# A change to a kernel

A Trainium2 kernel in raw Bass. Each change is traced through the code before it is run; then its result is given, and at the end why.

## The inputs

From the reference program:

~~~python
D_MODEL = 1024
BATCH = 1
SEQ = 256
DEPTH = 2
GRID_W = 64
CTX_LEN = 256
N_MIXERS = 2
N_A_LAYERS = (DEPTH + 1) // 2
N_B_LAYERS = DEPTH // 2
D_FF = 2816
N_MOD = 9
EPS = 1e-6
ROPE_BASE = 10000.0
Q_BLOCK = 128
NEG_INF = -1e30
A_HEADS = 8
A_HEAD_DIM = 64
A_V_DIM = 2 * A_HEAD_DIM
A_QKV_COLS = 3 * A_HEADS * A_V_DIM
A_WIDTH = A_HEADS * A_V_DIM
B_Q_HEADS = 16
B_KV_HEADS = 4
B_HEAD_DIM = 64
B_GROUP = B_Q_HEADS // B_KV_HEADS
B_QKV_COLS = (B_Q_HEADS + 2 * B_KV_HEADS) * B_HEAD_DIM
B_WIDTH = B_Q_HEADS * B_HEAD_DIM
WINDOW = 128
BAND_BLOCK = 128
DEPTH_2 = 1
N_HEADS_DIL = 6
N_HEADS_MOBA = 6
N_HEADS_MEM = 4
N_HEADS_MIX = N_HEADS_DIL + N_HEADS_MOBA + N_HEADS_MEM
HEAD_DIM = D_MODEL // N_HEADS_MIX
W_DIL = N_HEADS_DIL * HEAD_DIM
W_MOBA = N_HEADS_MOBA * HEAD_DIM
W_MEM = N_HEADS_MEM * HEAD_DIM
MIX_WIDTH = W_DIL + W_MOBA + W_MEM
IN_WIDTH = 3 * W_DIL + 3 * W_MOBA + W_MEM
DIL_CONFIGS = ((128, 1), (512, 4), (2048, 16))
MOBA_BLOCK = 256
MOBA_TOPK = 3
def setup_inputs(seed=0):
    out = dict(first_inputs(seed))
    for name, value in second_inputs(seed + 1).items():
        if name != "x":
            out[name + "_2"] = value
    return out
def setup_inputs(seed=0):
    import zlib
    import numpy as np
    out = dict(_drawn_inputs(seed))
    spreads = {}
    factors = {'a_q_gain': 2.822,
     'a_k_gain': 2.705,
     'b_q_gain': 7.103,
     'b_k_gain': 7.031,
     'b_sink': 8.0,
     'qg_dil_2': 5.651,
     'kg_dil_2': 5.344,
     'qg_moba_2': 5.583,
     'kg_moba_2': 5.316,
     'qg_mem_2': 4.609,
     'kg_mem_2': 4.853,
     'g_memtok_2': 3.481,
     'og_dil_2': 15.614,
     'og_moba_2': 15.169,
     'og_mem_2': 20.372,
     'g_ffn_2': 11.875}
    for name, (base, spread) in spreads.items():
        noise = np.random.default_rng([zlib.crc32(name.encode()), seed]).standard_normal(out[name].shape)
        drawn = base * np.exp(spread * noise) if base else spread * noise
        out[name] = jnp.asarray(drawn.astype(out[name].dtype))
    for name, factor in factors.items():
        out[name] = (out[name] * factor).astype(out[name].dtype)
    return out
~~~

## The kernel

This version passes the check below. Parts that the changes do not touch are left out, as marked.

~~~python
from contextlib import ExitStack
import concourse.bass as bass
from concourse import mybir
F32 = mybir.dt.float32
F32R = mybir.dt.float32r
U32 = mybir.dt.uint32
ACT = mybir.ActivationFunctionType
ALU = mybir.AluOpType
AX_X = mybir.AxisListType.X
P = 128
D = 1024
KC = D // P
NT = 256
HALVES = 2
FC = 22
WO_T = 3
R = 4
AHEAD = 3
HEAD = 64
EPS = 1e-6
NEG = -1.0e30
SCALE = HEAD ** -0.5
# ... lines 23 to 32 left out
BATCH_MAX = 10
SIDE_ADDS = 4 * ADA_TILES
C_AT = 2 * (BATCH_MAX - 1)
# ... lines 36 to 40 left out
ROUTE_CHUNKS = 44
# ... lines 42 to 49 stand in the diff
_at = 0
# ... lines 51 to 57 left out
def stream_plan():
    at, first = 0, {}
# ... lines 60 to 65 left out
        first[name] = at
# ... lines 67 to 70 left out
    at, got = len(ADA_ORDER), {}
# ... lines 72 to 77 left out
HOSTED = hosted_groups()
def ring_plan():
    at, first = 0, {}
# ... lines 81 to 86 left out
        first[name] = at
        at += n
    return first, at
RING, N_RING = ring_plan()
# ... lines 91 to 98 left out
def program(nc, w_stream, x_in, mem_in, small_in, const_in, rope_in, fan_in, mask_in, bias_in, sub_in, gelu_dram, out):
    with ExitStack() as ctx:
        def sb(name, shape, at, dt=F32):
            return nc.alloc_sbuf_tensor_at(name, shape, dt, offset=at)
        def sem(name):
            return ctx.enter_context(nc.semaphore(name))
        KB = 1024
# ... lines 106 to 109 left out
        X = sb("X", [P, HALVES, KC, NT], base + 48 * KB)
# ... lines 111 to 113 left out
        arena = base + 96 * KB
        scratch = arena + 88 * KB
# ... lines 116 to 121 left out
        Kc = sb("Kc", [P, KC, NT], arena + 8 * KB)
        Vc = sb("Vc", [P, 2, D], arena + 16 * KB)
# ... lines 124 to 130 stand in the diff
        S = sb("S", [P, 2, PEER_ROWS, P], arena + 8 * KB)
        cand = sb("cand", [P, 2, 8, 256], arena + 24 * KB)
# ... lines 133 to 143 left out
        stage_raw = sb("stage_raw", [P, 2, 512], scratch)
        stage_sq = sb("stage_sq", [P, 2, 512], scratch + 4 * KB)
        stage_rs = sb("stage_rs", [P, 2, 512], scratch + 8 * KB)
# ... lines 147 to 156 left out
        ident, ones, ones_head, rot = (consts[:, n, :] for n in range(4))
        small = sb("small", [P, N_SMALL], scratch + 22 * KB)
        mod = sb("mod", [P, 2, ADA_CHUNKS, 2], scratch + 24 * KB + 64)
        tiny = sb("tiny", [P, 64], scratch + 25 * KB + 192)
# ... lines 161 to 182 left out
        bank = [ctx.enter_context(nc.psum_tensor(f"bank{n}", [P, 512], F32)) for n in range(8)]
# ... lines 184 to 186 left out
        turned = sem("turned")
# ... lines 188 to 196 left out
        sq_ready = sem("sq_ready")
# ... lines 198 to 213 left out
        rs_ready = sem("rs_ready")
        mem_root = sem("mem_root")
        z_ready = sem("z_ready")
        y_ready = sem("y_ready")
# ... lines 218 to 225 left out
        table_loaded = sem("table_loaded")
# ... lines 227 to 232 left out
        def of(stage, name):
            key = f"{stage}_{name}"
            if key not in stage_sems:
                stage_sems[key] = sem(key)
            return stage_sems[key]
# ... lines 238 to 244 left out
        def width(halves):
            return NT * len(halves)
# ... lines 247 to 257 left out
        for name, halves, groups, src, (scale, shift), summed in (
                ("pre0", "LC", whole, x_src("LC"), modulated(0, 0, 1), False),
                ("mix_a", "LC", whole, x_src("LC"), modulated(0, 3, 4), True),
                ("post0", "LC", whole, x_src("LC"), modulated(0, 6, 7), True),
                ("pre1", "LC", whole, x_src("LC"), modulated(1, 0, 1), True),
                ("mix_b", "LC", whole, x_src("LC"), modulated(1, 3, 4), True),
# ... lines 264 to 325 left out
        PROJ = {
            "qkv_a": tile_list(("n", 8, "LC", "a_q", True, "Q"), ("n", 8, "LC", "a_k", True, "K"),
                               ("v", 8, "LC", None, False, "V")),
            "qkv_b": tile_list(("n", 2, "LC", "b_k", True, "K2"), ("v", 2, "LC", None, False, "V"),
                               ("n", 8, "L", "b_q", True, "Q")),
            "proj_c": tile_list(("n", 2, "C", "mem_k", False, "K6"), ("v", 2, "C", None, False, "V6"),
# ... lines 332 to 342 left out
        LAG = 2
# ... lines 344 to 354 left out
        def ada_group(pair, u):
            groups = HOSTED[pair]
            return groups[u // 2] if u < 2 * len(groups) else None
        def batch_after(pair, u, k):
            return pair in HOSTED and u - k == (ada_end if pair == "pair_a" else 2 * len(HOSTED[pair]) - 1)
        def after_ada(pair):
            return [RING["out_a"] + n for n in range(AHEAD)] if pair == "pair_a" else []
        def ada_half(u):
# ... lines 363 to 368 stand in the diff
        def selector(n):
# ... lines 370 to 379 left out
        def wi_steps(engine, f, step, unrolled=False):
            n, last = hosts(f), FC // 2
# ... lines 382 to 397 left out
        def unit_keys(pair, q):
            if pair == "pair_a":
                return (0, 512) if q < 2 else (NT, 512)
# ... lines 401 to 406 stand in the diff
            for to, src in ((small[:, :], small_in), (consts[:, :, :], const_in)):
                sp.dma_start(to, src).then_inc(in_loaded, 16)
# ... lines 409 to 483 left out
        def _(act):
# ... lines 485 to 499 left out
            def batch_out(host):
                if host[:2] == "wi":
                    act.wait_ge(part_summed, groups_before(int(host[2:]) + 1))
                else:
                    act.wait_ge(tile_used, ada_first(HOSTED[host][-1]) + ADA_TILES)
                nc.scalar.activation(batch_rows(host), STRIPS[host][:, :], ACT.Copy).then_inc(rows_ready, 1)
# ... lines 506 to 510 left out
            def root_of(to, src, bias):
                link(nc.scalar.activation(to, src, ACT.Ln, bias=bias))
                return nc.scalar.activation(to, to, ACT.Exp, scale=-0.5)
# ... lines 514 to 516 left out
                def root(half):
                    g = "LC".index(half)
                    act.wait_ge(x_sums_ready, sums_before(u) + g + 1)
                    root_of(stage_rs[:, g, 0:NT], sums_bank(half)[:, half_cols(half)], tiny[:, 0:1]).then_inc(rs_ready, 1)
# ... lines 521 to 555 left out
                def root(g):
                    if g >= 2:
                        act.wait_ge(z_ready, n["chunk_at"] + n["groups"][g - 2][0][-1] + 1)
                    root_of(stage_rs[:, g % 2, 0:width(hv)], bank[g][:, 0:width(hv)], tiny[:, 0:1]).then_inc(rs_ready, 1)
# ... lines 560 to 602 left out
            def ffn(f, halves, update):
# ... lines 604 to 610 left out
                def chunks(i, side, done):
# ... lines 612 to 623 left out
                    if f == 0 and isinstance(i, int) and i == 0:
# ... lines 625 to 627 left out
                        link(nc.scalar.activation(tiny[:, 8:9], tiny[:, 0:1], ACT.Silu))
                wi_steps(act, f, chunks)
# ... lines 630 to 636 stand in the diff
                    if tiles[k]["kind"] != "n":
                        return
                    y, w = tiles[k]["y"], width(tiles[k]["halves"])
# ... lines 640 to 650 stand in the diff
                        if old["kind"] == "n":
                            act.wait_ge(of(stage, "y_ready"), old["y"])
# ... lines 653 to 655 left out
                    ins.then_inc(of(stage, "evac_ready"), 1)
                    if t["kind"] == "n":
                        y = t["y"]
                        if y > 2:
# ... lines 660 to 668 stand in the diff
                    lo, hi = unit_keys("pair_a", q)
# ... lines 670 to 677 left out
                def copies(u):
# ... lines 679 to 686 left out
                def o_out(p):
                    act.wait_ge(of("pair_a", "pv_ready"), p + 1)
                    if p >= 2:
                        act.wait_ge(of("pair_a", "o_summed"), p - 1)
                    nc.scalar.activation(stage_sq[:, p % 2, :], value_bank("pair_a", p)[:, :], ACT.Square, scale=P ** -0.5
                                         ).then_inc(of("pair_a", "o_sq"), 1)
                    nc.scalar.activation(Q[:, p, :], value_bank("pair_a", p)[:, :], ACT.Copy
                                         ).then_inc(of("pair_a", "o_ready"), 1)
                def root(n, heads):
                    act.wait_ge(of("pair_a", "var_ready"), n + 1)
                    part = o_root[:, heads[0]:heads[-1] + 1, :]
                    root_of(part, part, tiny[:, 1:2]).then_inc(of("pair_a", "root_ready"), 1)
# ... lines 699 to 702 left out
                last = len(units_a)
# ... lines 704 to 721 left out
                    high(c)
# ... lines 723 to 729 stand in the diff
                    p, q = units[u]
                    lo, hi = unit_keys(pair, q)
                    n = hi - lo
                    act.wait_ge(of(pair, "max_ready"), u + 1)
# ... lines 734 to 740 stand in the diff
                        ins = nc.scalar.activation(tiny[:, 36 + 2 * (u % 3):38 + 2 * (u % 3)],
                                                   tiny[:, 28 + 2 * (u % 2):30 + 2 * (u % 2)], ACT.Exp)
                    ins.then_inc(of(pair, "p_ready"), 1)
                def copies(u):
# ... lines 745 to 756 left out
                def o_out(p):
                    act.wait_ge(of(pair, "pv_ready"), p + 1)
                    if pair == "pair_b":
                        nc.scalar.activation(H[:, 0, 0, p, :], value_bank(pair, p)[:, 0:NT], ACT.Copy
                                             ).then_inc(of(pair, "o_ready"), 1)
# ... lines 762 to 778 stand in the diff
                if halves == "LC":
# ... lines 780 to 793 left out
            nc.scalar.activation(tiny[:, 4:6], tiny[:, 2:4], ACT.Exp).then_inc(lam_ready, 1)
# ... lines 795 to 808 left out
            def load_rope():
                act.wait_ge(x_done, update_done(0))
                act.dma_start(rope[:, :, :], rope_in).then_inc(table_loaded, 16)
            def load_rope_mask():
                act.wait_ge(x_done, update_done(3))
                act.dma_start(rope[:, :, :], rope_in).then_inc(table_loaded, 16)
                act.dma_start(mask[:, :, :], mask_in).then_inc(table_loaded, 16)
# ... lines 816 to 822 left out
            ffn(1, "LC", 2)
# ... lines 824 to 831 stand in the diff
            ffn(3, "L", 5)
            act.wait_ge(x_done, update_done(5))
# ... lines 834 to 841 stand in the diff
            act.dma_start(sub[:, :, :], sub_in).then_inc(table_loaded, 16)
# ... lines 843 to 850 left out
            def early(i, q, first=False, at=0):
                split(t0 + at + q + AHEAD, i, R)
                gelu_out(i, q, first, at)
# ... lines 854 to 868 left out
            nc.scalar.activation(best_v[:, :, :, :], best_v[:, :, :, :], ACT.Exp).then_inc(of("peer", "exp_ready"), 1)
# ... lines 870 to 947 left out
        def _(dve):
# ... lines 949 to 953 left out
            def split(t, i=0, per=0):
                if isinstance(i, int):
                    t, per = t + per * i, 0
                    if t >= N_RING or is_ada(t):
                        return
                s = t % R
                dve.wait_ge(hi_ready, split_at(t) + 1 + per * i)
                nc.vector.tensor_tensor(w_lo[:, s, :], raw[:, s, :], w_hi[:, s, :].bitcast(F32), ALU.subtract
                                        ).then_inc(lo_ready, 1)
            def batch_store(host):
                groups = HOSTED[host]
                n = len(groups)
                dve.wait_ge(turned, BATCH[host] + 1)
                to, added = modulation(groups[0], n)
                src = STRIPS[host][:, 0:8 * n].rearrange("p (j n v) -> p n j v", j=4, v=2)
                nc.vector.tensor_tensor(to, src, added[:, :, :, None].to_broadcast([P, n, 4, 2]), ALU.add
                                        ).then_inc(mod_stored, 1)
# ... lines 971 to 983 left out
                def low(c):
                    dve.wait_ge(hh_ready, n["chunk_at"] + c + 1)
                    y = z_buf(c)
                    if n["shift"] is not None:
                        dve.wait_ge(y_ready, n["shifted_at"] + c + 1)
                        y = stage_y[:, c % 2, :]
                    nc.vector.tensor_tensor(h_ap(1, c, hv), cols(y, hv), h_ap(0, c, hv).bitcast(F32), ALU.subtract
                                            ).then_inc(hl_ready, 1)
# ... lines 992 to 998 left out
                            ins = nc.vector.scalar_tensor_tensor(out=cols(z_buf(c), hv), in0=n["src"](c),
                                                                 scalar=n["scale"](c, 0), in1=cols(rs, hv),
                                                                 op0=ALU.mult, op1=ALU.mult)
                        else:
                            ins = nc.vector.tensor_tensor(cols(z_buf(c), hv), n["src"](c), cols(rs, hv), ALU.mult)
# ... lines 1004 to 1020 left out
                def low(step):
                    half, c = step // KC, step % KC
                    dve.wait_ge(hh_ready, n["chunk_at"] + step + 1)
                    dve.wait_ge(y_ready, n["shifted_at"] + step + 1)
                    nc.vector.tensor_tensor(H[:, half, 1, c, :], stage_y[:, c % 2, half_cols("LC"[half])],
                                            H[:, half, 0, c, :].bitcast(F32), ALU.subtract).then_inc(hl_ready, 1)
# ... lines 1027 to 1077 left out
            def ffn(f, layer, which, halves, up):
# ... lines 1079 to 1136 left out
                if f == 2:
# ... lines 1138 to 1144 stand in the diff
                    to, c, w = t["to"], t["c"], width(t["halves"])
                    if stage == "proj_c":
# ... lines 1147 to 1149 left out
                def scaled(k):
# ... lines 1151 to 1155 left out
                    dve.wait_ge(of(stage, "rs_ready"), y)
                    to = stage_y[:, y % 2, 0:w] if t["rope"] else dest(t)
                    nc.vector.scalar_tensor_tensor(out=to, in0=stage_raw[:, k % 2, 0:w], scalar=sm(t["gain"]), in1=rs,
                                                   op0=ALU.mult, op1=ALU.mult).then_inc(of(stage, "y_ready"), 1)
                def second(k):
# ... lines 1161 to 1167 left out
                    src = bank[4 + z % 2][:, 0:w]
# ... lines 1169 to 1174 left out
                    else:
                        if z > 1:
                            dve.wait_ge(of(stage, "z_ready"), z - 1)
                        dve.wait_ge(of(stage, "y_ready"), y)
# ... lines 1179 to 1188 left out
                                        stage_z[HEAD * kv:HEAD * (kv + 1), 0, 0:w])
# ... lines 1190 to 1202 stand in the diff
            def attend_a():
                def maxima(u):
# ... lines 1205 to 1214 left out
                def weigh(u):
# ... lines 1216 to 1226 left out
                def o_squares(p):
                    dve.wait_ge(of("pair_a", "o_sq"), p + 1)
                    nc.vector.tensor_reduce(o_sums[:, p, :], stage_sq[:, p % 2, :].rearrange("p (q e) -> p q e", q=4),
                                            AX_X, ALU.add).then_inc(of("pair_a", "o_summed"), 1)
# ... lines 1231 to 1239 left out
                def scaled(c):
                    dve.wait_ge(of("pair_a", "o_ready"), c + 1)
                    o = Q[:, c, :].rearrange("p (q e) -> p q e", q=4)
                    nc.vector.tensor_tensor(o, o, o_root[:, c, :][:, :, None].to_broadcast([P, 4, P]), ALU.mult
                                            ).then_inc(of("pair_a", "o_scaled"), 1)
                def low(c):
                    dve.wait_ge(of("pair_a", "oh_ready"), c + 1)
                    nc.vector.scalar_tensor_tensor(out=h_ap(1, c, "LC"), in0=cols(head_bank(c), "LC"), scalar=sm("a_sub"),
                                                   in1=h_ap(0, c, "LC").bitcast(F32), op0=ALU.mult, op1=ALU.subtract
                                                   ).then_inc(of("pair_a", "ol_ready"), 1)
# ... lines 1250 to 1281 left out
                for c in range(3, KC):
# ... lines 1283 to 1289 stand in the diff
                    p, q = units[u]
                    lo, hi = unit_keys(pair, q)
# ... lines 1292 to 1297 stand in the diff
                    for c in range(2):
                        src = bank[2 * b + c][:, 0:n]
                        head = 2 * p + c
                        if pair == "pair_b":
                            add, least = mask[:, q, :], sm("sink", head)
# ... lines 1303 to 1309 stand in the diff
                        nc.vector.tensor_tensor(tiny[:, 28 + 2 * b:30 + 2 * b], sm("sink", 2 * p, 2), top, ALU.subtract)
                    nc.vector.tensor_scalar(tiny[:, 16 + 2 * b:18 + 2 * b], top, -1.0, None,
                                            ALU.mult).then_inc(of(pair, "max_ready"), 1)
                def weigh(u):
# ... lines 1314 to 1326 left out
                def low(p):
# ... lines 1328 to 1345 stand in the diff
            nc.vector.memset(cs[:, :, :], 0.0)
# ... lines 1347 to 1349 left out
            nc.vector.memset(tiny[:, 0:1], EPS).then_inc(const_made, 1)
            dve.wait_ge(in_loaded, 32)
            nc.vector.tensor_copy(ident_kept[:, :], ident).then_inc(of("peer", "ident_kept"), 1)
# ... lines 1353 to 1359 left out
            nc.vector.tensor_reduce(strip_sum[:, :], ident.rearrange("p (n w) -> p w n", w=STRIP)[:, 0:C_AT + 2, :], AX_X,
                                    ALU.add).then_inc(cs_ready, 1)
# ... lines 1362 to 1369 left out
            def first_norm():
                n = NORMS["pre0"]
                rs = stage_rs[:, 0, :]
                def z(c):
                    if c >= 4:
                        dve.wait_ge(hl_ready, c - 3)
                    nc.vector.tensor_tensor(cols(z_buf(c), "LC"), X[:, :, c, :], cols(rs, "LC"), ALU.mult).then_inc(z_ready, 1)
# ... lines 1377 to 1382 left out
                def low(c):
                    dve.wait_ge(y_ready, c + 1)
                    dve.wait_ge(hh_ready, c + 1)
                    nc.vector.tensor_tensor(h_ap(1, c, "LC"), cols(stage_y[:, c % 2, :], "LC"), h_ap(0, c, "LC").bitcast(F32),
                                            ALU.subtract).then_inc(hl_ready, 1)
# ... lines 1388 to 1435 left out
            ffn(2, 1, 2, "LC", 3)
# ... lines 1437 to 1444 stand in the diff
            nc.vector.tensor_tensor(H[:, 1, 1, :, :], mem[:, :, :], H[:, 1, 0, :, :].bitcast(F32), ALU.subtract
# ... lines 1446 to 1453 stand in the diff
            norm("ffn_c")
# ... lines 1455 to 1471 left out
            dve.wait_ge(of("peer_q", "z_ready"), PEER_ROWS)
# ... lines 1473 to 1658 left out
        def _(pe):
# ... lines 1660 to 1700 left out
            def batch_turn(host):
                pe.wait_ge(rows_ready, BATCH[host] + 1)
                turn(STRIPS[host], batch_rows(host), len(HOSTED[host]))
            def ada_product(pair, g, tiles):
                row = g - HOSTED[pair][0]
                for n in tiles:
                    t = ada_first(g) + n
                    pe.wait_ge(raw_loaded[t % R], 16 * (t // R + 1))
                for n in tiles:
                    strips(STRIPS[pair], n, raw[:, (ada_first(g) + n) % R, :], row, row == 0).then_inc(tile_used, 1)
# ... lines 1711 to 1817 left out
            def rows(update, row):
# ... lines 1819 to 1823 left out
                for half in "LC" if n else ():
                    for m in range(KC - n, KC):
                        pe.wait_ge(x_done, piece_count(update, m - 4 if half == "L" else 4 + m - (KC - n)))
# ... lines 1827 to 1833 stand in the diff
                    first_products(name, [proj_bank(k) for k in range(AHEAD)], t0, tiles[0]["halves"])
                def tile_product(k):
                    if k >= 3:
                        pe.wait_ge(of(stage, "evac_ready"), k - 2)
                        if tiles[k - 3]["kind"] == "n":
                            pe.wait_ge(of(stage, "sq_ready"), tiles[k - 3]["y"])
# ... lines 1840 to 1882 stand in the diff
                pe.wait_ge(of("qkv_a", "z_ready"), last["z"])
                def scores(u):
# ... lines 1885 to 1903 left out
                def values(p):
# ... lines 1905 to 1908 left out
                    for q in range(4):
                        cut = slice(q * P, (q + 1) * P)
                        first = unit_keys("pair_a", q)[0] // P
# ... lines 1912 to 1940 left out
            def first_heads(targets, t0):
                turn_heads(range(4))
                for k in range(KC):
                    pe.wait_ge(of("pair_a", "ol_ready"), k + 1)
                    for n, to in enumerate(targets):
# ... lines 1946 to 1948 left out
                        if k == KC - 1:
# ... lines 1950 to 1967 stand in the diff
                        rows = slice(HEAD * c, HEAD * (c + 1))
# ... lines 1969 to 1973 left out
                def transposes(u):
# ... lines 1975 to 1980 stand in the diff
                        for b in range((hi - lo) // P):
                            ins = nc.tensor.transpose(bank[4 + c][:, b * P:(b + 1) * P],
                                                      probs[:, u % 3, c, b * P:(b + 1) * P], ident)
                    ins.then_inc(of(pair, "tr_ready"), 1)
                def values(u):
                    p, q = units[u]
# ... lines 1987 to 1992 stand in the diff
                    for k in range(nk):
                        for c in range(2):
# ... lines 1995 to 1997 left out
                            ins = nc.tensor.matmul(to[HEAD * c:HEAD * (c + 1), cut], v, t[:, k, cut], start=k == 0,
# ... lines 1999 to 2016 stand in the diff
# ... lines 2017 to 2051 left out
            attend_a()
# ... lines 2053 to 2066 stand in the diff
            t0 = RING["peer"]
            t1, t2 = t0 + EARLY_CHUNKS, t0 + 2 * EARLY_CHUNKS
            pe.wait_ge(of("peer_q", "z_ready"), PEER_ROWS)
# ... lines 2070 to 2080 left out
            for n in range(3):
                for t in range(2):
                    src = sel[:, n, t, :] if n < 2 else gate_tok[:, t, :]
# ... lines 2084 to 2165 left out
    first = EARLY_CHUNKS
# ... lines 2167 to 2240 left out
~~~

## The check

Each version is built for the chip and then run in the instruction-level simulator with its race detector on. The run must end, and the outputs must be finite and agree with the reference within bounds. A version can fail by a data race, a semaphore race, a deadlock, NaN or inf, wrong values, a read of memory that it has not written, or a refusal by the build. The simulator fills memory that was never written with NaN and refuses most reads of bytes that still belong to an earlier tile.

## Change 1, to the kernel above

~~~diff
--- before.py
+++ after.py
@@ -42,8 +42,6 @@
 EXP_CHUNKS = 32
 SPREAD_GROUPS = 256 // TOKENS_PER_GROUP
 EARLY_CHUNKS = ROUTE_CHUNKS + SPREAD_GROUPS
-WARM_TAIL = {"qkv_b": 2, "proj_c": 1}
-WARM_FIRST = {"pair_b": 7, "pair_c": 2}
 POOL_LOWS = (range(0, 13), range(17, 27))
 UPDATES = (("LC", 1), ("LC", 2), ("LC", 1), ("LC", 1), ("L", 0), ("L", 0), ("L", 0))
 SMALL = {}
@@ -124,7 +122,8 @@
         bias = sb("bias", [P, 12, 2, NT], arena + 24 * KB)
         pT = sb("pT", [P, 2, 2 * D], arena + 48 * KB)
         probs = sb("probs", [P, 3, 2, 512], arena + 64 * KB)
-        logits = sb("logits", [P, 2, 2, 512], scratch)
+        logits_b = sb("logits_b", [P, 2, 2, 512], arena + 24 * KB)
+        logits_c = sb("logits_c", [P, 2, 2, NT], arena + 76 * KB)
         rope = sb("rope", [P, 2, 512], arena + 80 * KB)
         mask = sb("mask", [P, 2, 512], arena + 84 * KB)
         sub = sb("sub", [P, PEER_ROWS, P], arena)
@@ -363,6 +362,8 @@
             return range(2 * (u % 2), 2 * (u % 2) + 2)
         def ada_first(g):
             return RING["pair_a"] + ADA_TILES * (g - HOSTED["pair_a"][0])
+        HIGHS_B = {4: 0, 7: 1, 10: 2}
+        LOWS_B = {5: 0, 8: 1, 11: 2}
         STRIPS = {"wi0": bank[4], "pair_a": bank[5], "wi1": bank[4], "wi2": bank[4]}
         def batch_rows(host):
             return stage_sq[:, 0, :] if host[:2] == "wi" else ada_rows[:, :]
@@ -401,6 +402,16 @@
             return (0, 512) if pair == "pair_b" else (0, NT)
         def proj_bank(k):
             return bank[(1, 6, 7)[k % 3]]
+        def logits(pair, u, c, n):
+            return (logits_b if pair == "pair_b" else logits_c)[:, u % 2, c, 0:n]
+        def sums_out(stage, k):
+            tiles = PROJ[stage]
+            own = stage in ("qkv_b", "proj_c") and k >= len(tiles) - 2
+            return (proj_bank(k) if own else bank[2 + tiles[k]["y"] % 2])[:, 0:width(tiles[k]["halves"])]
+        def pair_ready(pair, p):
+            if pair == "pair_b":
+                return "z_ready", 5 + p
+            return "y_ready", 6 + p if p < 3 else 9 + p
         block = ctx.enter_context(nc.Block())
         @block.sync
         def _(sp):
@@ -630,7 +641,7 @@
                 root_table()
                 for m in range(KC):
                     rows_out(update, m, next_splits(f"wo{f}", update, m))
-            def project(stage):
+            def project(stage, early=None):
                 tiles = PROJ[stage]
                 t0 = RING[stage]
                 def root(k):
@@ -640,11 +651,14 @@
                     act.wait_ge(of(stage, "ss_ready"), y)
                     if y > 2:
                         act.wait_ge(of(stage, "y_ready"), y - 2)
-                    root_of(stage_rs[:, y % 2, 0:w], bank[2 + y % 2][:, 0:w], tiny[:, 0:1]
+                    root_of(stage_rs[:, y % 2, 0:w], sums_out(stage, k), tiny[:, 0:1]
                             ).then_inc(of(stage, "rs_ready"), 1)
                 for k, t in enumerate(tiles):
                     w = width(t["halves"])
-                    split(t0 + k + AHEAD)
+                    if stage != "qkv_b" or k + AHEAD < len(tiles):
+                        split(t0 + k + AHEAD)
+                    if early and k == len(tiles) - 1:
+                        early(0)
                     act.wait_ge(tile_used, t0 + k + 1)
                     if k >= 2:
                         old = tiles[k - 2]
@@ -660,9 +674,15 @@
                             act.wait_ge(of(stage, "ss_ready"), y - 2)
                         nc.scalar.activation(stage_sq[:, y % 2, 0:w], proj_bank(k)[:, 0:w], ACT.Square,
                                              scale=HEAD ** -0.5).then_inc(of(stage, "sq_ready"), 1)
-                    if k >= 1:
+                    if k >= 1 and not (stage == "proj_c" and k == len(tiles) - 1):
                         root(k - 1)
+                if stage == "proj_c":
+                    early(1)
+                    root(len(tiles) - 2)
+                    return lambda: root(len(tiles) - 1)
                 root(len(tiles) - 1)
+                if stage == "qkv_b":
+                    early(1)
             def attend_a():
                 def exps(u):
                     p, q = units_a[u]
@@ -723,7 +743,7 @@
                 root(1, LATE_HEADS)
                 for c in range(3, KC):
                     high(c)
-            def attend(pair):
+            def attention(pair):
                 plan = PAIRS[pair]
                 units, per = plan["units"], plan["per"]
                 def exps(u):
@@ -734,7 +754,7 @@
                     if u >= 3:
                         act.wait_ge(of(pair, "tr_ready"), u - 2)
                     for c in range(2):
-                        ins = nc.scalar.activation(probs[:, u % 3, c, 0:n], logits[:, u % 2, c, 0:n], ACT.Exp,
+                        ins = nc.scalar.activation(probs[:, u % 3, c, 0:n], logits(pair, u, c, n), ACT.Exp,
                                                    bias=tiny[:, 16 + 2 * (u % 2) + c:17 + 2 * (u % 2) + c], scale=1.0,
                                                    accum_out=tiny[:, 20 + 2 * (u % 3) + c:21 + 2 * (u % 3) + c])
                     if pair == "pair_b":
@@ -762,17 +782,19 @@
                     else:
                         nc.scalar.activation(Qc[:, p, :], value_bank(pair, p)[:, 0:NT], ACT.Copy
                                              ).then_inc(of(pair, "o_ready"), 1)
-                for u in range(len(units) + LAG + 1):
-                    if batch_after(pair, u, 1):
-                        batch_out(pair)
-                    if LAG <= u < len(units) + LAG:
-                        copies(u - LAG)
-                    if u < len(units):
-                        exps(u)
-                    if u > LAG and (u - LAG) % per == 0:
-                        o_out((u - LAG) // per - 1)
-                for t in after_ada(pair):
-                    split(t)
+                def steps(last_root=None):
+                    for u in range(LAG, len(units) + LAG + 1):
+                        if u < len(units) + LAG:
+                            copies(u - LAG)
+                        if u < len(units):
+                            exps(u)
+                        if u == LAG and last_root:
+                            last_root()
+                        if pair == "pair_b" and u in HIGHS_B:
+                            split(RING["out_b"] + HIGHS_B[u])
+                        if u > LAG and (u - LAG) % per == 0:
+                            o_out((u - LAG) // per - 1)
+                return exps, steps
             def project_out(stage, halves, update):
                 if stage == "out_b":
                     root_table()
@@ -824,8 +846,9 @@
             norm_by_halves("pre1", next_splits("wo1", 2, KC - 1)[1], nothing)
             ffn(2, "LC", 3)
             norm_by_halves("mix_b", next_splits("wo2", 3, KC - 1)[1], load_rope_mask)
-            project("qkv_b")
-            attend("pair_b")
+            exps, steps = attention("pair_b")
+            project("qkv_b", exps)
+            steps()
             project_out("out_b", "L", 4)
             norm("post1")
             nc.scalar.activation(H[:, 1, 0, :, :], mem[:, :, :], ACT.Copy).then_inc(mem_split, 1)
@@ -834,8 +857,9 @@
             act.dma_start(bias[:, :, :, :], bias_in).then_inc(table_loaded, 16)
             norm("mix_c")
             act.wait_ge(hl_ready, norm_done("mix_c"))
-            project("proj_c")
-            attend("pair_c")
+            exps, steps = attention("pair_c")
+            last_root = project("proj_c", exps)
+            steps(last_root)
             norm("og_c")
             project_out("out_c", "L", 6)
             act.wait_ge(x_done, update_done(6))
@@ -1138,7 +1162,7 @@
                     adjust(1, (4, 7), (8,)).then_inc(mod_ready, 1)
                     dve.wait_ge(mod_ready, 6)
                 rows_out(f"wo{f}", up, lambda m, half: mod_col(layer, which, m, half), WO_T)
-            def project(stage):
+            def project(stage, early=None):
                 tiles = PROJ[stage]
                 t0 = RING[stage]
                 def dest(t):
@@ -1190,13 +1214,41 @@
                         else:
                             ins = nc.vector.tensor_tensor(dest(t), stage_z[:, 0, 0:w], stage_z[:, 1, 0:w], ALU.add)
                     ins.then_inc(of(stage, "z_ready"), 1)
-                for k in range(len(tiles) + 2):
-                    if k < len(tiles):
+                end = len(tiles)
+                for k in range(end + 2 if not early else end - 2):
+                    if k < end and (stage != "qkv_b" or k + AHEAD < end):
                         split(t0 + k + AHEAD)
-                    if 1 <= k <= len(tiles):
+                    if 1 <= k <= end:
                         scaled(k - 1)
                     if k >= 2:
                         second(k - 2)
+                if stage == "qkv_b":
+                    maxima, weigh = early
+                    second(end - 4)
+                    maxima(0)
+                    scaled(end - 3)
+                    second(end - 3)
+                    weigh(0)
+                    maxima(1)
+                    scaled(end - 2)
+                    second(end - 2)
+                    maxima(2)
+                    weigh(1)
+                    scaled(end - 1)
+                    second(end - 1)
+                if stage == "proj_c":
+                    maxima, weigh = early
+                    split(t0 + end - 2 + AHEAD)
+                    second(end - 4)
+                    maxima(0)
+                    maxima(1)
+                    second(end - 3)
+                    weigh(0)
+                    split(t0 + end - 1 + AHEAD)
+                    maxima(2)
+                    weigh(1)
+                    scaled(end - 2)
+                    scaled(end - 1)
             def signed_rope(loaded):
                 dve.wait_ge(table_loaded, loaded)
                 link(nc.vector.tensor_scalar(rope[:, 1, :], rope[:, 1, :], turn_sign, None, ALU.mult))
@@ -1283,7 +1335,7 @@
                     if c + 3 < KC:
                         scaled(c + 3)
                     low(c)
-            def attend(pair):
+            def attention(pair):
                 plan = PAIRS[pair]
                 units, per = plan["units"], plan["per"]
                 def maxima(u):
@@ -1292,6 +1344,8 @@
                     n = hi - lo
                     b = u % 2
                     top = tiny[:, 32 + 2 * b:34 + 2 * b]
+                    if u == 0:
+                        dve.wait_ge(table_loaded, {"pair_b": 48, "pair_c": 64}[pair])
                     dve.wait_ge(of(pair, "s_ready"), u + 1)
                     if u >= 2:
                         dve.wait_ge(of(pair, "p_ready"), u - 1)
@@ -1303,7 +1357,7 @@
                         else:
                             add = bias[:, head, q, :] if head < 12 else zeros[:, 0:NT]
                             least = -3.0e38
-                        ins = nc.vector.tensor_tensor_reduce(logits[:, b, c, 0:n], src, add, SCALE, least,
+                        ins = nc.vector.tensor_tensor_reduce(logits(pair, u, c, n), src, add, SCALE, least,
                                                              ALU.add, ALU.max, top[:, c:c + 1])
                     link(ins)
                     if pair == "pair_b":
@@ -1328,18 +1382,17 @@
                     dve.wait_ge(of(pair, "o_ready"), p + 1)
                     nc.vector.tensor_tensor(H[:, 0, 1, p, :], value_bank(pair, p)[:, 0:NT], H[:, 0, 0, p, :].bitcast(F32),
                                             ALU.subtract).then_inc(of(pair, "ol_ready"), 1)
-                dve.wait_ge(table_loaded, {"pair_b": 48, "pair_c": 64}[pair])
-                for u in range(len(units) + LAG + 2):
-                    if batch_after(pair, u, 3):
-                        batch_store(pair)
-                    if u < len(units):
-                        maxima(u)
-                    if 1 <= u <= len(units):
-                        weigh(u - 1)
-                    if pair == "pair_b" and u > LAG + 1 and (u - LAG - 1) % per == 0:
-                        low((u - LAG - 1) // per - 1)
-                for t in after_ada(pair):
-                    split(t)
+                def steps():
+                    for u in range(LAG + 1, len(units) + LAG + 2):
+                        if u < len(units):
+                            maxima(u)
+                        if u <= len(units):
+                            weigh(u - 1)
+                        if pair == "pair_b" and u in LOWS_B:
+                            split(RING["out_b"] + LOWS_B[u])
+                        if pair == "pair_b" and u > LAG + 1 and (u - LAG - 1) % per == 0:
+                            low((u - LAG - 1) // per - 1)
+                return maxima, weigh, steps
             def project_out(stage, gate, halves, up):
                 rows_out(stage, up, lambda m, half: sm("one") if gate is None else mod_col(gate, 5, m, half), 1)
             nc.vector.memset(zeros[:, :], 0.0)
@@ -1437,8 +1490,9 @@
             norm_by_halves("mix_b", next_splits("wo2", 3, KC - 1)[1],
                            lambda: late_rows("wo2", 3, "C", lambda m, half: mod_col(1, 2, m, half), WO_T))
             signed_rope(48)
-            project("qkv_b")
-            attend("pair_b")
+            maxima, weigh, steps = attention("pair_b")
+            project("qkv_b", (maxima, weigh))
+            steps()
             project_out("out_b", 1, "L", 4)
             norm("post1")
             dve.wait_ge(mem_split, 2)
@@ -1446,8 +1500,9 @@
                                     ).then_inc(mem_split, 1)
             ffn(3, 1, 8, "L", 5)
             norm("mix_c")
-            project("proj_c")
-            attend("pair_c")
+            maxima, weigh, steps = attention("pair_c")
+            project("proj_c", (maxima, weigh))
+            steps()
             dve.wait_ge(of("pair_c", "o_ready"), KC)
             norm("og_c")
             project_out("out_c", None, "L", 6)
@@ -1827,7 +1882,7 @@
                         row(m, half, 3 if half == "C" and m == KC - n else None)
                 if not n:
                     x_sums(update, halves)
-            def project(stage, name=None):
+            def project(stage, name=None, early=None):
                 tiles = PROJ[stage]
                 t0 = RING[stage]
                 if name:
@@ -1840,43 +1895,67 @@
                     if stage == "proj_c" and k == 4:
                         pe.wait_ge(hl_ready, norm_done("mix_c"))
                     product(proj_bank(k), t0 + k, tiles[k]["halves"])
-                if not name:
-                    tile_product(0)
-                for k in range(len(tiles) + 2):
-                    if (AHEAD if name else 1) <= k + 1 < len(tiles):
-                        tile_product(k + 1)
-                    if 1 <= k <= len(tiles) and tiles[k - 1]["kind"] == "n":
-                        y, w = tiles[k - 1]["y"], width(tiles[k - 1]["halves"])
-                        if k == len(tiles):
-                            keep_warm(bank[0], WARM_TAIL.get(stage, 0))
-                        pe.wait_ge(of(stage, "sq_ready"), y)
-                        if y > 2:
-                            pe.wait_ge(of(stage, "rs_ready"), y - 2)
-                        nc.tensor.matmul(bank[2 + y % 2][:, 0:w], ones_head, stage_sq[:, y % 2, 0:w], start=True,
-                                         stop=True).then_inc(of(stage, "ss_ready"), 1)
-                    if k < 2:
-                        continue
-                    t = tiles[k - 2]
-                    if t["kind"] == "n":
-                        continue
+                def head_sums(k):
+                    if not 0 <= k < len(tiles) or tiles[k]["kind"] != "n":
+                        return
+                    y, w = tiles[k]["y"], width(tiles[k]["halves"])
+                    pe.wait_ge(of(stage, "sq_ready"), y)
+                    if y > 2:
+                        pe.wait_ge(of(stage, "rs_ready"), y - 2)
+                    nc.tensor.matmul(sums_out(stage, k), ones_head, stage_sq[:, y % 2, 0:w], start=True,
+                                     stop=True).then_inc(of(stage, "ss_ready"), 1)
+                def rotation(k):
+                    if not 0 <= k < len(tiles) or tiles[k]["kind"] == "n":
+                        return
+                    t = tiles[k]
                     z, w = t["z"], width(t["halves"])
                     if z > 2:
                         pe.wait_ge(of(stage, "z_ready"), z - 2)
                     to = bank[4 + z % 2]
+                    pe.wait_ge(of(stage, "evac_ready"), k + 1)
                     if t["kind"] == "v":
-                        pe.wait_ge(of(stage, "evac_ready"), k - 1)
                         for b in range(w // P):
-                            ins = nc.tensor.transpose(to[:, b * P:(b + 1) * P],
-                                                      stage_raw[:, (k - 2) % 2, b * P:(b + 1) * P], ident)
+                            ins = nc.tensor.transpose(to[:, b * P:(b + 1) * P], stage_raw[:, k % 2, b * P:(b + 1) * P],
+                                                      ident)
                     else:
-                        pe.wait_ge(of(stage, "evac_ready"), k - 1)
                         if z == 1:
                             pe.wait_ge(table_loaded, 80)
                         for b in range(2):
-                            ins = nc.tensor.matmul(to[:, b * P:(b + 1) * P],
-                                                   stage_raw[:, (k - 2) % 2, b * P:(b + 1) * P], sub[:, t["c"], :],
-                                                   start=True, stop=True)
+                            ins = nc.tensor.matmul(to[:, b * P:(b + 1) * P], stage_raw[:, k % 2, b * P:(b + 1) * P],
+                                                   sub[:, t["c"], :], start=True, stop=True)
                     ins.then_inc(of(stage, "rot_ready"), 1)
+                if not name:
+                    tile_product(0)
+                end = len(tiles)
+                for k in range(end + 2 if not early else end - 4):
+                    if (AHEAD if name else 1) <= k + 1 < end:
+                        tile_product(k + 1)
+                    head_sums(k - 1)
+                    rotation(k - 2)
+                if stage == "qkv_b":
+                    for k in range(end - 4, end - 2):
+                        head_sums(k - 1)
+                        tile_product(k + 1)
+                    head_sums(end - 3)
+                    early(0)
+                    tile_product(end - 1)
+                    head_sums(end - 2)
+                    early(1)
+                    head_sums(end - 1)
+                if stage == "proj_c":
+                    for k in range(end - 4, end - 2):
+                        tile_product(k + 1)
+                        head_sums(k - 1)
+                        rotation(k - 2)
+                    rotation(end - 4)
+                    early(0)
+                    early(1)
+                    rotation(end - 3)
+                    tile_product(end - 1)
+                    head_sums(end - 2)
+                    early(2)
+                    early(None)
+                    head_sums(end - 1)
             def attend_a():
                 last = PROJ["qkv_a"][-1]
                 pe.wait_ge(of("qkv_a", "y_ready"), last["y"])
@@ -1950,18 +2029,23 @@
                             ins.then_inc(tile_used, 1)
                     if k + 4 < KC:
                         turn_heads(range(k + 4, k + 5))
-            def attend(pair):
+            def attention(pair):
                 plan = PAIRS[pair]
                 units, per, stage = plan["units"], plan["per"], plan["proj"]
-                last = PROJ[stage][-1]
-                keep_warm(bank[0], WARM_FIRST[pair])
-                if last["y"]:
-                    pe.wait_ge(of(stage, "y_ready"), last["y"])
-                pe.wait_ge(of(stage, "z_ready"), last["z"])
+                tiles = PROJ[stage]
                 q_of = Qc if pair == "pair_c" else Q
                 def scores(u):
                     p, q = units[u]
                     lo, hi = unit_keys(pair, q)
+                    if u == 0:
+                        pe.wait_ge(of(stage, "evac_ready"), len(tiles) - 2)
+                        if tiles[-3]["kind"] == "n":
+                            pe.wait_ge(of(stage, "sq_ready"), tiles[-3]["y"])
+                    if u == 1:
+                        pe.wait_ge(of(stage, "rs_ready"), tiles[-1]["y"] - 2)
+                    if q == 0:
+                        name, at = pair_ready(pair, p)
+                        pe.wait_ge(of(stage, name), at)
                     if u >= 2:
                         pe.wait_ge(of(pair, "max_ready"), u - 1)
                     for c in range(2):
@@ -1975,6 +2059,8 @@
                     p, q = units[u]
                     lo, hi = unit_keys(pair, q)
                     pe.wait_ge(of(pair, "w_ready"), u + 1)
+                    if u == 0:
+                        pe.wait_ge(of(stage, "z_ready"), max(t["z"] for t in tiles if t["kind"] == "v"))
                     if u >= 1:
                         pe.wait_ge(of(pair, "pT_ready"), u)
                     for c in range(2):
@@ -1987,6 +2073,8 @@
                     pe.wait_ge(of(pair, "pT_ready"), u + 1)
                     if p >= 2 and q == 0:
                         pe.wait_ge(of(pair, "ol_ready" if pair == "pair_b" else "o_ready"), p - 1)
+                    if p < 2 and q == 0:
+                        pe.wait_ge(of(stage, "rs_ready"), tiles[-2 + p]["y"])
                     to = value_bank(pair, p)
                     cut = slice(q * P, (q + 1) * P)
                     nk = 4 if pair == "pair_b" else 2
@@ -1999,18 +2087,20 @@
                                                    stop=k == nk - 1)
                     if q == per - 1:
                         ins.then_inc(of(pair, "pv_ready"), 1)
-                for u in range(len(units) + LAG + 1):
-                    if u < len(units):
+                def first(u):
+                    if u is None:
+                        transposes(0)
+                    else:
                         scores(u)
-                    if LAG <= u < len(units) + LAG:
-                        transposes(u - LAG)
-                    if u > LAG:
-                        values(u - LAG - 1)
-                    if batch_after(pair, u, 2):
-                        batch_turn(pair)
-                    g = ada_group(pair, u) if pair in HOSTED else None
-                    if g is not None:
-                        ada_product(pair, g, ada_half(u))
+                def steps(u0, turned):
+                    for u in range(u0, len(units) + LAG + 1):
+                        if u < len(units):
+                            scores(u)
+                        if turned + LAG <= u < len(units) + LAG:
+                            transposes(u - LAG)
+                        if u > LAG:
+                            values(u - LAG - 1)
+                return first, steps
             def keep_warm(to, n):
                 for _ in range(n):
                     nc.tensor.matmul(to[:, :], ident_kept[:, :], zeros[:, :], start=True, stop=True)
@@ -2053,14 +2143,16 @@
             project_out("out_a", "LC", 1, "heads")
             ffn(1, "post0", "LC", 2)
             ffn(2, "pre1", "LC", 3)
-            project("qkv_b", "mix_b")
-            attend("pair_b")
+            first, steps = attention("pair_b")
+            project("qkv_b", "mix_b", first)
+            steps(2, 0)
             pe.wait_ge(of("pair_b", "ol_ready"), KC)
             project_out("out_b", "L", 4)
             ffn(3, "post1", "L", 5)
             pe.wait_ge(mem_split, 3)
-            project("proj_c")
-            attend("pair_c")
+            first, steps = attention("pair_c")
+            project("proj_c", None, first)
+            steps(3, 1)
             sums("og_c")
             project_out("out_c", "L", 6, "og_c")
             project("peer_q", "ffn_c")
~~~

### Trace

1. Hunks in order.
- Constants: WARM_TAIL and WARM_FIRST go.
- `logits` leaves `scratch` for `logits_b` (arena+24 KiB) and `logits_c` (arena+76 KiB).
- HIGHS_B and LOWS_B name steps that split out_b chunks.
- Helpers `logits()`, `sums_out`, `pair_ready`.
- ACT: `project` takes `early`; the last roots move; `attention` returns `exps, steps`.
- DVE: `project` interleaves `maxima`/`weigh`; the `table_loaded` wait moves into `maxima(0)`.
- PE: `head_sums`, `rotation`, interleaved `early`; `scores`, `transposes` and `values` gain waits; the opening waits on last y and z go.
- Callers change to match.

2. Space. `logits_b` is 2·2·512·4 = 8 KiB, arena 24..32. `logits_c` is 4 KiB, 76..80. `pT` is 48..64, `probs` is 64..76, `rope` begins at 80, so `logits_c` fills a gap among the printed names. `bias` is 24 KiB at 24..48 and overlaps `logits_b`, but ACT loads it only after `x_done` for update 5, later than pair_b. Where Q, K2 and V lie is left out; no clash with 24..32 follows from a printed line. Leaving scratch is needed, since `stage_raw` and `stage_sq` at scratch are now live beside logits.

3. qkv_b numbering: end = 12. Tiles 0,1 are b_k (y 1,2; z 1,2), tiles 2,3 are v (z 3,4), tiles 4..11 are b_q (y 3..10, z 5..12). `pair_ready` gives z 5+p, which is tile 4+p. DVE increments z in order, so z ≥ 5 covers K2 also. V is covered by `max(t["z"] ... "v")` = 4 before `transposes(0)`, which precedes every `values`.

4. PSUM for qkv_b. `scores(0)` writes banks 0 and 1 (2b+c). Tile 9 = end-3 has 9%3 = 0, bank 1; is it drained? The waits `evac_ready` 10 and `sq_ready` 8 close it. `scores(1)` writes banks 2,3; head sums up to y = 8 lie there, and the wait is `rs_ready` ≥ 10-2 = 8. Tiles 10 and 11 put sums in their own banks 6 and 7. The first `values` of pairs 0 and 1 wait for `rs_ready` 9 and 10 respectively. `value_bank` is left out, but these waits cover banks 6 and 7 in that order.

5. Does the own-bank sum overwrite a product still being evacuated? `head_sums(10)` waits `sq_ready` 9. On ACT the evacuation of tile 10 is issued before its Square, and the Trainium skill states that ScalarE is strict FIFO; it also says back-to-back ACTIVATEs overlap by about 93 ns, so FIFO alone is not a proof for every access. The evacuation reads the same bank and has the same width as the Square that follows it, and it increments `evac_ready` itself. The Square increments only when it finishes, at least one full stream later. The residual risk is how the detector counts in-order completion.

6. Queue walk for qkv_b. PE: loop k = 0..7 reaches product 8 and sums 6; then sums 7, product 9, sums 8, product 10, sums 9, scores 0, product 11, sums 10, scores 1, sums 11. DVE: loop k = 0..9 reaches scaled 8, second 7; then second 8, maxima 0, scaled 9, second 9, weigh 0, maxima 1, scaled 10, second 10, maxima 2, weigh 1, scaled 11, second 11. ACT at k = 11: exps 0, evac 11, Square, root 10; then root 11, exps 1.
Could exps 0 block maxima 0? It needs scores 0, which needs evac 10 (ACT k = 9) and z 5: both earlier. Product 11 needs split 11, made at k = 8 on ACT and DVE. Evac 11 needs y 8 = scaled 9, whose rs 8 comes from root(9) at ACT k = 10. Root 10 needs ss 9 from sums 10. Root 11 needs ss 10 from sums 11, behind scores 1, which asks only rs 8. Maxima 2 needs scores 2, first in `steps(2, 0)`, asking max_ready 1 and z 6. Weigh 1 needs exps 1, after root 11. No cycle.

7. `steps` for pair_b. PE u = 2: scores 2, transposes 0. u = 3: scores 3, transposes 1, values 0. ACT u = 2: copies 0, exps 2; DVE u = 3: maxima 3, weigh 2. Middle, u = 5: DVE maxima 5, weigh 4, split, low 0; `o_ready` 1 comes from ACT u = 4. Ends: ACT u = 18 gives o_out 7, DVE u = 19 gives low 7, PE u = 18 gives values 15. All 16 units are covered once.

8. Ring chunks. With `k + AHEAD < end`, project splits stop at tile 11. out_b chunks 0,1,2 are split at ACT u = 4,7,10 and DVE u = 5,8,11: same three chunks as before, same order, each once. Their slots held tiles 8, 9, 10, all consumed by then.

9. proj_c. `pair_ready` gives y 6..8 and 12..16, so y runs to 16; the tile list's tail is left out, but `rotation(end-4)`, `rotation(end-3)` and two closing `scaled` calls imply v, v, n, n. The 8 v tiles that implies make end = 24, and end-3 = 21 sits in bank 1. `scores(0)` waits evac 22; `scores(1)` waits rs 14; tiles 22, 23 use banks 6, 7 for their sums.
PE tail: product 21, sums 19, rotation 18, product 22, rotation 19, rotation 20, scores 0, scores 1, rotation 21, product 23, sums 22, scores 2, transposes 0, sums 23. DVE tail: split 25, second 20, maxima 0, maxima 1, second 21, weigh 0, split 26, maxima 2, weigh 1, scaled 22, scaled 23. ACT: k = 22 splits 25; k = 23 splits 26, exps 0, evac 23; then exps 1, root 22, and in `steps` copies 0, exps 2, root 23.

10. Does that tail block? Evac 22 reuses `stage_raw[0]` after rotation 20, issued before scores. Product 23 needs evac 21 and split 23 (k = 20). Transposes 0 needs weigh 0, which needs exps 0 and second 21; scores 0 and rotation 21 both precede it on PE, and z 8 frees banks 4,5. Sums 23 needs Square 23, whose evac needs rotation 21. Scaled 23 needs root 23, after exps 2, which needs maxima 2, earlier on DVE. Scores for p = 6 ask y 15. `steps(3, 1)` starts transposes at u = 3, so unit 0 is not repeated.

11. Other stages. For qkv_a and peer_q `early` is None: loops run to end+2, `rotation(k-2)` waits `evac_ready` k-1 in the old numbering, and `sums_out` returns the old bank. The removed hosting lines act only for hosted pairs; STRIPS names pair_a and the wi hosts only. `table_loaded` 48 and 64 now gate `maxima(0)`, the first user of mask and bias. Logits slot u%2 is rewritten after `p_ready` u-1, as printed.

12. Weighing. No fault was reached. The riskiest new access is the sum written into a tile's own product bank, closed by `pe.wait_ge(of(stage, "sq_ready"), y)` with the in-order evacuation, and by the `rs_ready` wait in `values`. Residual doubt: hidden arena placements around 24..32 KiB. The forecast is a pass.

Verdict before the run: it passes the check (chance of passing: 77 in 100).

### Result

The version passed the check. It also gave the right result on a Trainium2 chip.

## Why change 1 passed

A near version failed with a data race:

~~~text
PsumBankConflict: PSUM bank conflict (core 0): Activation READ(bank7) and the earlier PE WRITE(bank7) both use PSUM bank 7, partitions 0-31, and nothing orders them: the earlier instruction is PE instruction #6919 and engine Activation is only synchronized with PE instructions through #6918.
Prior Instruction I-16306 :  PE Matmult wait:S[qkv_b_rs_ready]>=7 out=[dt.float32@bank7_set+256:[[512, 128], [1, 256]]] in=[dt.float32@stage_sq_85_set+512:[[1024, 128], [1, 256]], dt.float32@consts_96_set+256:[[512, 128], [1, 128]]] start_tensor_calc=True stop_tensor_calc=True tile_size=(128, 128) tile_position=(0, 0)  update:S[qkv_b_ss_ready]++1
[cut]
~~~

From that version to this one (the hunks that bear on the fault; 4 others are left out):

~~~diff
--- before.py
+++ after.py
@@ -407,9 +407,6 @@
         def sums_out(stage, k):
             tiles = PROJ[stage]
-            w = width(tiles[k]["halves"])
-            if stage in ("qkv_b", "proj_c") and k >= len(tiles) - 2:
-                at = NT if k == len(tiles) - 2 else 0
-                return proj_bank(len(tiles) - 1)[:, at:at + w]
-            return bank[2 + tiles[k]["y"] % 2][:, 0:w]
+            own = stage in ("qkv_b", "proj_c") and k >= len(tiles) - 2
+            return (proj_bank(k) if own else bank[2 + tiles[k]["y"] % 2])[:, 0:width(tiles[k]["halves"])]
         def pair_ready(pair, p):
             if pair == "pair_b":
@@ -2074,6 +2074,6 @@
                     if p >= 2 and q == 0:
                         pe.wait_ge(of(pair, "ol_ready" if pair == "pair_b" else "o_ready"), p - 1)
-                    if p == 1 and q == 0:
-                        pe.wait_ge(of(stage, "rs_ready"), tiles[-1]["y"])
+                    if p < 2 and q == 0:
+                        pe.wait_ge(of(stage, "rs_ready"), tiles[-2 + p]["y"])
                     to = value_bank(pair, p)
                     cut = slice(q * P, (q + 1) * P)
~~~

The riskiest place is the tail of `qkv_b`, where `product 11` and the sums of tile 10 are issued back to back. Tile 11 is in `proj_bank(11)`, bank 7. ACT evacuates it after `act.wait_ge(tile_used, t0 + k + 1)`, which covers the product but not the following sums.

The near version put the sums of tile 10 at `proj_bank(len(tiles) - 1)[:, at:at + w]` with `at = NT`: bank 7, columns from 256. The message names that matmul: `bank7_set+256`, with `qkv_b_rs_ready` >= 7, so y = 9, tile 10. ACT was synchronised only through #6918, likely product 11, and the sums are #6919. The Activation read is not named; likely it is the evacuation of tile 11. Disjoint columns do not help: the Trainium skill counts a PSUM collision by bank and 32-partition quadrant, as the message does.

`proj_bank(k) if own` now puts these sums in bank 6, tile 10's own. `pe.wait_ge(of(stage, "sq_ready"), y)` holds them until the Square, issued after the evacuation, has finished. Tile 11's sums follow its own Square into bank 7. `pe.wait_ge(of(stage, "rs_ready"), tiles[-2 + p]["y"])` guards each first `values`, 9 and 10 here. The near version on a chip: not run.

The trace in hindsight. The forecast was right. Steps 4 and 5 decided it: own banks 6 and 7, `sq_ready` before the sums, `rs_ready` 9 and 10 before the first values. Recounted, the tails of steps 6, 9 and 10 agree with the code. Step 9 inferred 24 tiles; the printed widths agree: `IN_WIDTH` 2560 gives 20 tiles, plus 4 for memory keys and values. Step 2 rested on left-out placements and step 4 on the left-out `value_bank`. The simulator pass settles both in the checker, along with step 5's doubt about evacuation and Square order; the chip gave the right result too.

To carry over. When a reduction's PSUM output moves into a bank that also holds a product, check that the writer waits for every other engine's last read of that bank, by bank and quadrant and not by column. A reader that waits only for the product does not cover a matmul issued after it.
